# Hybrid transformer block: gated recurrence, top-k sparse attention, squared-ReLU feed-forward

A Trainium2 kernel in Tile, and a series of changes to it. Each change is traced through the code, then its result is given.

The kernel runs one block over 512 tokens of width 1024: an indexer picks 128 keys per query, a convolution and gated recurrence form one branch, sixteen attention heads the other, and a gated merge and a squared-ReLU feed-forward follow. Each fp32 operand of a dense block is split into a high and a low F32R tile, so a block over 1024 input rows is 24 matmuls that accumulate in one PSUM tile of tag `acc`. `Feed` decides at build time in which order instructions are emitted: it advances `fd.now` by the estimated time of each matmul, runs a callback when its time has come, and otherwise takes one step of the first job in `dense`. All matmuls and transposes stay in that order through `tc.keep_in_program_order`, while Tile adds the waits between the engines and hands out slots. Most [128, 512] tiles share tag `a` of the `act` pool, and the `lru`, `attn` and `ff` pools follow one another in the remaining SBUF.

## The inputs

The reference program's inputs, by name, type and shape:

~~~text
x: float32 [1, 512, 1024]
norm1_w: float32 [1, 1024]
w_in: float32 [1, 1024, 6216]
conv_w: float32 [1, 4, 1024]
conv_b: float32 [1, 1024]
rg_wa: float32 [1, 16, 64, 64]
rg_ba: float32 [1, 1024]
rg_wx: float32 [1, 16, 64, 64]
rg_bx: float32 [1, 1024]
rg_lambda: float32 [1, 1024]
q_norm_w: float32 [1, 64]
k_norm_w: float32 [1, 64]
idx_k_norm_w: float32 [1, 64]
w_o_rnn: float32 [1, 1024, 1024]
w_o_attn: float32 [1, 1024, 1024]
gate_b: float32 [1, 2, 1024]
w_out: float32 [1, 1024, 1024]
norm2_w: float32 [1, 1024]
w_ff_in: float32 [1, 1024, 4096]
w_ff_out: float32 [1, 4096, 1024]
~~~

## The kernel

This version passes the check below.

~~~python
import heapq
from collections import deque
from contextlib import ExitStack
import numpy as np
import concourse.bass as bass
import concourse.tile as tile
from concourse import bacc, mybir
from concourse.bass_utils import run_bass_kernel_spmd
from concourse.masks import make_identity
F32 = mybir.dt.float32
F32R = mybir.dt.float32r
AF = mybir.ActivationFunctionType
ALU = mybir.AluOpType
PSUM = bass.MemoryType.PSUM
D = 1024
T = 512
KT = 8
NT = 4
HD = 64
IDXH = 8
DFF = 4096
EPS = 1e-6
TOPK = 128
IDX_SCALE = (64 ** -0.5) * (IDXH ** -0.5)
HIDDEN = -2.0e38
TAKEN = -3.0e38
MASKED = -1.0e30
V_N1, V_CW, V_CB, V_BA, V_BX, V_LAM, V_GB, V_N2, V_END = 0, 8, 40, 48, 56, 64, 72, 88, 96
LAT_IK, LAT_K, LAT_CONV, LAT_Q, LAT_SM, LAT_PT = 6000, 8000, 7000, 5000, 2500, 2500
IDX_DT, SEL_DT, ATT_DT = 1200, 1600, 2500
class Feed:
    def __init__(self):
        self.now = 0.0
        self.heap = []
        self.dense = deque()
        self.n = 0
    def later(self, delay, fn):
        self.n += 1
        heapq.heappush(self.heap, (self.now + delay, self.n, fn))
    def run(self):
        while self.heap or self.dense:
            if self.heap and self.heap[0][0] <= self.now:
                heapq.heappop(self.heap)[2]()
            elif self.dense:
                job = self.dense.popleft()
                if next(job, self) is not self:
                    self.dense.appendleft(job)
            else:
                self.now = self.heap[0][0]
def build(tc, out, xT, w_x, w_iq, w_vi, w_k, w_q, w_or, w_oa, w_o, w_f1, w_f2, w_bd, vec, nw):
    nc = tc.nc
    act, dve, pool, pe = nc.scalar, nc.vector, nc.gpsimd, nc.tensor
    st = ExitStack()
    sb = st.enter_context(tc.tile_pool(name="const", bufs=1))
    stg = st.enter_context(tc.tile_pool(name="stg", bufs=3))
    ab = st.enter_context(tc.tile_pool(name="act", bufs=66))
    ps = st.enter_context(tc.tile_pool(name="ps", bufs=4, space=PSUM))
    fd = Feed()
    later, dense = fd.later, fd.dense
    serial = [0]
    def name(p):
        serial[0] += 1
        return f"{p}{serial[0]}"
    def A(dt=F32, p="a", src=None, tag="a"):
        t_ = (src or ab).tile([128, 512], dt, tag=tag, name=name(p))
        return t_
    def P(tag="acc", bufs=4):
        t_ = ps.tile([128, 512], F32, tag=tag, bufs=bufs, name=name("ps"))
        return t_
    def small(n, p):
        t_ = sb.tile([128, n], F32, tag=name(p), name=name(p))
        return t_
    def f(t_):
        return t_.bitcast(F32)
    def mm(o, a, b, first, last):
        tc.keep_in_program_order(pe.matmul(o, lhsT=a, rhs=b, start=first, stop=last))
        fd.now += max(o.shape[-1], 256) / 2.4 + 3
    def mm3(o, a, b, first, last):
        mm(o, a[0], b[0], first, False)
        mm(o, a[0], b[1], False, False)
        mm(o, a[1], b[0], False, last)
    def flip(o, a):
        tc.keep_in_program_order(pe.transpose(o, f(a), ident))
        fd.now += 110
    def unit(src, n=1024, eng=None):
        raw = stg.tile([128, 1024], F32, tag="raw", name=name("raw"))
        nc.sync.dma_start(raw[:, :n], src)
        h = stg.tile([128, 1024], F32R, tag="wh", name=name("wh"))
        l = stg.tile([128, 1024], F32R, tag="wl", name=name("wl"))
        act.copy(h[:, :n], raw[:, :n])
        (eng or dve).tensor_tensor(l[:, :n], raw[:, :n], f(h)[:, :n], op=ALU.subtract)
        return h, l
    def block(src, x, done, eng=None):
        def job():
            o = P()
            for i, s_ in enumerate(src):
                u = unit(s_, eng=eng)
                for k in range(KT):
                    s = slice(k * 128, (k + 1) * 128)
                    mm3(o, (u[0][:, s], u[1][:, s]), x[8 * i + k], i == 0 and k == 0, i == len(src) - 1 and k == KT - 1)
                    yield
            done(o)
        dense.append(job())
    def split(src, p="s", eng=None, src_pool=None, tag="a"):
        h = A(F32R, p + "h", src_pool, tag)
        l = A(F32R, p + "l", src_pool, tag)
        act.copy(h, src)
        (eng or dve).tensor_tensor(l, src, f(h), op=ALU.subtract)
        return h, l
    def transposes(blocks, lo, p):
        tp = P("T", 2)
        for j, b in enumerate(blocks):
            flip(tp[:, lo + j * 128:lo + (j + 1) * 128], b)
        o = A(F32R, p)
        act.copy(o[:, lo:lo + 128 * len(blocks)], tp[:, lo:lo + 128 * len(blocks)])
        return o
    def tok(t):
        return slice(t * 128, (t + 1) * 128)
    def vcol(c):
        return vt[:, c:c + 1]
    xr, xw, xn = [], [], []
    vt = sb.tile([128, V_END], F32, tag="vt", name="vt")
    nwt = sb.tile([128, 192], F32, tag="nwt", name="nwt")
    ident = sb.tile([128, 128], F32, tag="ident", name="ident")
    ones = sb.tile([128, 128], F32, tag="ones", name="ones")
    mhalf = sb.tile([128, 16], F32, tag="mhalf", name="mhalf")
    sacc = A(p="sacc")
    def load_x(k):
        r_ = A(p="xr")
        nc.sync.dma_start(r_, xT[k])
        if k == 0:
            nc.sync.dma_start(vt, vec)
        xr.append(r_)
    def split_x(k):
        h = A(F32R, "xwh")
        l = A(F32R, "xwl")
        act.activation(h, xr[k], AF.Copy, scale=vcol(V_N1 + k))
        dve.scalar_tensor_tensor(l, xr[k], vcol(V_N1 + k), f(h), op0=ALU.mult, op1=ALU.subtract)
        xw.append((h, l))
    def square_x(k):
        if k == 0:
            act.activation(sacc, xr[k], AF.Square)
        else:
            sq = A(p="sq")
            act.activation(sq, xr[k], AF.Square)
            pool.tensor_tensor(sacc, sacc, sq, op=ALU.add)
    rstd = small(4, "rstd")
    rstd2 = small(4, "rstd2")
    rb = A(p="rb")
    def statistics():
        st_ps = P("T", 2)
        for t in range(NT):
            mm(st_ps[:, t:t + 1], sacc[:, tok(t)], ones[:, 0:1], True, True)
        dve.tensor_scalar(rstd, st_ps[:, 0:4], 1.0 / D, EPS, op0=ALU.mult, op1=ALU.add)
        pool.tensor_tensor(rstd, rstd, mhalf[:, :4], op=ALU.pow)
        dg = A(p="dg")
        for t in range(NT):
            pool.tensor_scalar(dg[:, tok(t)], ident, rstd[:, t:t + 1], 1.0, op0=ALU.mult, op1=ALU.mult)
        pool.tensor_tensor(rstd2, rstd, rstd, op=ALU.mult)
        def spread():
            rb_ps = P("T", 2)
            mm(rb_ps, ones, dg, True, True)
            fd.now += 640
            act.copy(rb, rb_ps)
            for k in range(KT):
                dve.scalar_tensor_tensor(xr[k], xr[k], vcol(V_N1 + k), rb, op0=ALU.mult, op1=ALU.mult)
                xn.append(split(xr[k], "xn", pool))
        later(4500, spread)
    iqs, iqT, iks, ikT, iwc, vst, kT = [], [], [], [], [], [], []
    ksh, ksl = [], []
    wqk = small(64, "wqk")
    def iq_job():
        o = [P() for _ in range(3)]
        for u in range(4):
            load_x(2 * u)
            load_x(2 * u + 1)
            w = unit(w_iq[u])
            if u == 0:
                make_identity(nc, ident)
                pool.memset(ones, 1.0)
                pool.memset(mhalf, -0.5)
            for kk in range(2):
                k = 2 * u + kk
                split_x(k)
                s = slice(kk * 512, kk * 512 + 512)
                for i in range(3):
                    ts_ = tok(i + 1)
                    mm3(o[i], (xw[k][0][:, ts_], xw[k][1][:, ts_]), (w[0][:, s], w[1][:, s]), k == 0, k == KT - 1)
                    yield
                square_x(k)
        nc.sync.dma_start(nwt, nw)
        for i in range(3):
            pair = []
            for hf in range(2):
                t_ = A(F32R, "iqs")
                v = t_.rearrange("p (n s d) -> p n s d", n=4, s=2)
                src = o[i][:, hf * 256:(hf + 1) * 256].rearrange("p (n d) -> p n d", n=4)
                act.copy(v[:, :, 0, :], src)
                dve.tensor_tensor(v[:, :, 1, :], src, f(v[:, :, 0, :]), op=ALU.subtract)
                pair.append(t_)
            iqs.append(pair)
        for h in range(IDXH):
            later(5500 + 700 * h, lambda h=h: iqT.append(transposes(
                [iqs[i][h // 4][:, tok(h % 4)] for i in range(3)], 128, "iqT")))
        later(2500, statistics)
    def norm_coef(ssq, n, t, p):
        c = small(n, p)
        dve.tensor_scalar(c, ssq, rstd2[:, t:t + 1], 1.0 / HD, op0=ALU.mult, op1=ALU.mult)
        pool.tensor_scalar(c, c, 1.0, EPS, op0=ALU.mult, op1=ALU.add)
        pool.tensor_tensor(c, c, mhalf[:, :n], op=ALU.pow)
        pool.tensor_scalar(c, c, rstd[:, t:t + 1], 1.0, op0=ALU.mult, op1=ALU.mult)
        return c
    def vi_evac(t, vps):
        vn = A(p="vn")
        act.activation(vn[:, :256], vps[:, 0:256], AF.Copy, scale=rstd[:, t:t + 1])
        ikn = vn[:, 256:320]
        sq = vn[:, 320:384]
        ssq = small(1, "ssq")
        act.activation(sq, vps[:, 256:320], AF.Square, accum_out=ssq)
        c = norm_coef(ssq, 1, t, "cik")
        dve.scalar_tensor_tensor(ikn, vps[:, 256:320], c, nwt[:, 128:192], op0=ALU.mult, op1=ALU.mult)
        wt_ = small(8, "iw")
        dve.tensor_scalar(wt_, vps[:, 320:328], rstd2[:, t:t + 1], IDX_SCALE, op0=ALU.mult, op1=ALU.mult)
        iwc.append(wt_)
        vs = A(F32R, "vs")
        v = vs.rearrange("p (n s d) -> p n s d", n=4, s=2)
        vnv = vn[:, 0:256].rearrange("p (n d) -> p n d", n=4)
        act.copy(v[:, :, 0, :], vnv)
        dve.tensor_tensor(v[:, :, 1, :], vnv, f(v[:, :, 0, :]), op=ALU.subtract)
        vst.append(vs)
        ik = A(F32R, "iks")
        for r in range(2):
            act.copy(ik[:, r * 64:(r + 1) * 64], ikn)
        for r in range(2):
            dve.tensor_tensor(ik[:, 128 + r * 64:192 + r * 64], ikn, f(ik[:, 0:64]), op=ALU.subtract)
        iks.append(ik)
    def k_evac(t, kps):
        kn = A(p="kn")
        kv = kn[:, 0:256].rearrange("p (n d) -> p n d", n=4)
        sq = kn[:, 256:512]
        act.activation(sq, kps[:, :256], AF.Square)
        ssq = small(4, "kssq")
        dve.reduce_sum(ssq, sq.rearrange("p (n d) -> p n d", n=4), axis=mybir.AxisListType.X)
        c = norm_coef(ssq, 4, t, "ck")
        for g in range(4):
            dve.scalar_tensor_tensor(kn[:, g * 64:(g + 1) * 64], kps[:, g * 64:(g + 1) * 64], c[:, g:g + 1], wqk,
                                     op0=ALU.mult, op1=ALU.mult)
        hh = A(F32R, "ksh")
        ll = A(F32R, "ksl")
        hv = hh.rearrange("p (n s d) -> p n s d", n=4, s=2)
        lv = ll.rearrange("p (n s d) -> p n s d", n=4, s=2)
        for r in range(2):
            act.copy(hv[:, :, r, :], kv)
            dve.tensor_tensor(lv[:, :, r, :], kv, f(hv[:, :, 0, :]), op=ALU.subtract)
        ksh.append(hh)
        ksl.append(ll)
    def natural(pieces, per, n, x, evac, eng=None):
        def job():
            w = [unit(p_, p_.shape[-1], eng) for p_ in pieces]
            for t in range(NT):
                o = P()
                for k in range(KT):
                    s = slice((k % per) * n, (k % per) * n + n)
                    u = w[k // per]
                    mm3(o[:, :n], (x[k][0][:, tok(t)], x[k][1][:, tok(t)]), (u[0][:, s], u[1][:, s]), k == 0, k == KT - 1)
                    yield
                evac(t, o)
        return job()
    def vi_done():
        dve.tensor_tensor(wqk, nwt[:, 0:64], nwt[:, 64:128], op=ALU.mult)
        for s in range(2):
            later(LAT_IK + 600 * s, lambda s=s: ikT.append(
                transposes([iks[t][:, s * 128:(s + 1) * 128] for t in range(NT)], 0, "ikT")))
        later(LAT_IK + 2500, lambda: index_scores(0))
    def k_done():
        for g in range(4):
            for x_ in range(2):
                def go(g=g, x_=x_):
                    src = (ksh, ksl)[x_]
                    kT.append(transposes([src[t][:, tok(g)] for t in range(NT)], 0, "kT"))
                later(LAT_K + 1500 * (2 * g + x_), go)
    def then(fn):
        def job():
            fn()
            return
            yield
        dense.append(job())
    scores = [None] + [A(p="score") for _ in range(3)]
    b0 = sb.tile([128, 128], F32, tag="bias0", name="bias0")
    bias = [b0, None, None, None]
    def index_scores(i):
        h, t = i // 3, 1 + i % 3
        nk = 128 * (t + 1)
        sp_ = P("S", 2)
        mm(sp_[:, :nk], iqT[h][:, tok(t)], ikT[0][:, :nk], True, False)
        mm(sp_[:, :nk], iqT[h][:, tok(t)], ikT[1][:, :nk], False, True)
        rel = A(p="rel")
        act.activation(rel[:, :nk], sp_[:, :nk], AF.Relu)
        if h == 0:
            dve.tensor_scalar(scores[t][:, :nk], rel[:, :nk], iwc[t][:, 0:1], None, op0=ALU.mult)
        else:
            dve.scalar_tensor_tensor(scores[t][:, :nk], rel[:, :nk], iwc[t][:, h:h + 1], scores[t][:, :nk],
                                     op0=ALU.mult, op1=ALU.add)
        if i < 3 * IDXH - 1:
            later(IDX_DT, lambda: index_scores(i + 1))
        else:
            for t in range(1, NT):
                pool.memset(scores[t][0:64, 128 * t + 64:128 * t + 128], HIDDEN)
            pool.memset(b0, 0.0)
            pool.memset(b0[0:64, 64:128], MASKED)
            later(IDX_DT, lambda: selection(1, 0))
    m8 = [small(8, "m8") for _ in range(NT)]
    def selection(t, r):
        nk = 128 * (t + 1)
        dve.max(m8[t], scores[t][:, :nk])
        dve.match_replace(scores[t][:, :nk], m8[t], scores[t][:, :nk], TAKEN)
        if r < TOPK // 8 - 1:
            later(SEL_DT, lambda: selection(t, r + 1))
            return
        dve.tensor_scalar(scores[t][:, :nk], scores[t][:, :nk], TAKEN, MASKED, op0=ALU.not_equal, op1=ALU.mult)
        bias[t] = scores[t]
        if t < NT - 1:
            later(SEL_DT, lambda: selection(t + 1, 0))
        else:
            ready("selection")
    c_th = small(8, "cth")
    c_ex = small(8, "cex")
    def softplus():
        lam = vt[:, V_LAM:V_LAM + 8]
        la = small(8, "la")
        sp = small(8, "sp")
        z = small(8, "z")
        z2 = small(8, "z2")
        dve.tensor_scalar(sp, lam, -1.0, None, op0=ALU.mult)
        dve.tensor_tensor(la, lam, sp, op=ALU.min)
        act.activation(la, la, AF.Exp)
        dve.tensor_scalar(z, la, 2.0, None, op0=ALU.add)
        dve.reciprocal(z, z)
        dve.tensor_tensor(z, z, la, op=ALU.mult)
        dve.tensor_tensor(z2, z, z, op=ALU.mult)
        dve.tensor_scalar(la, z2, 2.0 / 19, 2.0 / 17, op0=ALU.mult, op1=ALU.add)
        for n in range(15, 0, -2):
            dve.tensor_tensor(la, la, z2, op=ALU.mult)
            dve.tensor_scalar(la, la, 2.0 / n, None, op0=ALU.add)
        dve.tensor_tensor(la, la, z, op=ALU.mult)
        dve.scalar_tensor_tensor(sp, sp, 0.0, la, op0=ALU.max, op1=ALU.add)
        dve.tensor_scalar(c_th, sp, 4.0, None, op0=ALU.mult)
        dve.tensor_scalar(c_ex, sp, -8.0, None, op0=ALU.mult)
    lst = ExitStack()
    lb = lst.enter_context(tc.tile_pool(name="lru", bufs=20))
    L = lambda p, dt=F32: A(dt, p, lb, "l")
    bd = []
    xc, xcs, ri, ii, hs, y = {}, {}, {}, {}, {}, [None] * KT
    def load_gates():
        for j in range(2):
            raw = stg.tile([128, 1024], F32, tag="raw", name=name("raw"))
            nc.sync.dma_start(raw, w_bd[j])
            bd.append([split(raw[:, i * 512:(i + 1) * 512], "bd") for i in range(2)])
    def conv(c, o):
        xs = lb.tile([128, 516], F32, tag="xs", bufs=2, name=name("xs"))
        pool.memset(xs[:, 0:3], 0.0)
        act.copy(xs[:, 3:515], o)
        a = L("xc")
        act.activation(a, o, AF.Identity, bias=vcol(V_CB + c), scale=vcol(V_CW + 24 + c))
        for j in range(3):
            dve.scalar_tensor_tensor(a, xs[:, j:j + 512], vcol(V_CW + 8 * j + c), a, op0=ALU.mult, op1=ALU.add)
        xc[c] = a
        xcs[c] = split(a, "xc", None, lb, "l")
        later(LAT_CONV, lambda: gates(c))
    def gates(c):
        s = tok(c % 4)
        for j, (dst, vb) in enumerate(((ri, V_BA), (ii, V_BX))):
            o = P()
            w = bd[j][c // 4]
            mm3(o, (w[0][:, s], w[1][:, s]), xcs[c], True, True)
            t_ = L("gate")
            act.activation(t_, o, AF.Sigmoid, bias=vcol(vb + c))
            dst[c] = t_
        if c % 4 == 3:
            recur(c // 4)
    def recur(quad):
        cs = range(4 * quad, 4 * quad + 4)
        for c in cs:
            t2 = L("t2")
            act.activation(t2, ri[c], AF.Tanh, scale=c_th[:, c:c + 1])
            act.activation(ri[c], ri[c], AF.Exp, scale=c_ex[:, c:c + 1])
            dve.scalar_tensor_tensor(t2, ri[c], 1.0, t2, op0=ALU.add, op1=ALU.mult)
            pool.tensor_scalar(ri[c], t2, -1.0, 1.0, op0=ALU.mult, op1=ALU.add)
            dve.scalar_tensor_tensor(t2, t2, 2.0, t2, op0=ALU.subtract, op1=ALU.mult)
            pool.tensor_tensor(xc[c], xc[c], ii[c], op=ALU.mult)
            ii[c] = t2
        for c in cs:
            act.activation(ii[c], ii[c], AF.Sqrt, scale=-1.0)
            pool.tensor_tensor(xc[c], xc[c], ii[c], op=ALU.mult)
            dve.tensor_tensor_scan(xc[c], ri[c], xc[c], 0.0, op0=ALU.mult, op1=ALU.add)
            hs[c] = xc[c]
    def gelu(c, o):
        t_ = L("gelu")
        act.activation(t_, o, AF.Gelu_apprx_tanh)
        def go():
            if c not in hs:
                later(500, go)
                return
            dve.tensor_tensor(hs[c], hs[c], t_, op=ALU.mult)
            y[c] = split(hs[c], "y")
        go()
    m0, g1 = [None] * KT, [None] * KT
    def gate0(c, o):
        g_ = A(p="m0")
        act.activation(g_, o, AF.Sigmoid, bias=vcol(V_GB + c))
        m0[c] = g_
    def rnn_out(c, o):
        dve.tensor_tensor(m0[c], m0[c], o, op=ALU.mult)
    def gate1(c, o):
        g_ = A(p="g1")
        act.activation(g_, o, AF.Identity, bias=vcol(V_GB + 8 + c))
        g1[c] = g_
    ya = [None] * KT
    qs, qT = {}, {}
    at = None
    started = set()
    def ready(what):
        started.add(what)
        if {"selection", "q0"} <= started:
            later(0, lambda: head(0))
    def q_evac(g):
        def evac(t, o):
            qn = at.tile([128, 512], F32, tag="qn", name=name("qn"))
            act.activation(qn[:, 256:512], o[:, :256], AF.Square)
            c = small(4, "cq")
            dve.reduce_sum(c, qn[:, 256:512].rearrange("p (n d) -> p n d", n=4), axis=mybir.AxisListType.X)
            dve.tensor_scalar(c, c, 1.0 / HD, EPS, op0=ALU.mult, op1=ALU.add)
            pool.tensor_tensor(c, c, mhalf[:, :4], op=ALU.pow)
            for j in range(4):
                dve.tensor_scalar(qn[:, j * 64:(j + 1) * 64], o[:, j * 64:(j + 1) * 64], c[:, j:j + 1], None,
                                  op0=ALU.mult)
            q_ = A(F32R, "qs")
            v = q_.rearrange("p (n s d) -> p n s d", n=4, s=2)
            qv = qn[:, 0:256].rearrange("p (n d) -> p n d", n=4)
            act.copy(v[:, :, 0, :], qv)
            dve.tensor_tensor(v[:, :, 1, :], qv, f(v[:, :, 0, :]), op=ALU.subtract)
            qs[g, t] = q_
        return evac
    def q_flip(g):
        for j in range(4):
            def go(j=j):
                qT[4 * g + j] = transposes([qs[g, t][:, tok(j)] for t in range(NT)], 0, "qT")
                if j == 3 and g == 0:
                    later(2000, lambda: ready("q0"))
            later(LAT_Q + 800 * j, go)
    def start_q(g):
        dense.appendleft(natural([w_q[g, u] for u in range(2)], 4, 256, xn, q_evac(g)))
        nonlocal_job = dense[0]
        def chain():
            yield from nonlocal_job
            q_flip(g)
        dense[0] = chain()
    yt = {}
    def head(h):
        pth = at.tile([128, 2048], F32R, tag="pth", name=name("pth"))
        ptl = at.tile([128, 2048], F32R, tag="ptl", name=name("ptl"))
        g = h // 4
        if h % 4 == 0 and g < 3:
            start_q(g + 1)
        def score(t):
            nk = 128 * (t + 1)
            sp_ = P("S", 2)
            q_ = qT[h][:, tok(t)]
            mm(sp_[:, :nk], q_, kT[2 * g][:, :nk], True, False)
            mm(sp_[:, :nk], q_, kT[2 * g + 1][:, :nk], False, True)
            sm = at.tile([128, 512], F32, tag="sm", bufs=3, name=name("sm"))
            st_ = at.tile([128, 4], F32, tag="st", bufs=6, name=name("st"))
            dve.tensor_tensor_reduce(sm[:, :nk], sp_[:, :nk], bias[t][:, :nk], -0.125, 3.0e38, ALU.add, ALU.min,
                                     st_[:, 0:1])
            act.activation(sm[:, :nk], sm[:, :nk], AF.Exp, bias=st_[:, 0:1], scale=-1.0, accum_out=st_[:, 1:2])
            dve.reciprocal(st_[:, 2:3], st_[:, 1:2])
            pool.tensor_scalar(sm[:, :nk], sm[:, :nk], st_[:, 2:3], 1.0, op0=ALU.mult, op1=ALU.mult)
            later(LAT_SM + 4 * nk, lambda: probs(t, sm))
            if t < NT - 1:
                later(ATT_DT * (0.4 + 0.15 * (t + 1) * 2), lambda: score(t + 1))
            elif h < 15:
                later(ATT_DT, lambda: head(h + 1))
        def probs(t, sm):
            nk = 128 * (t + 1)
            tp = P("T", 2)
            for j in range(t + 1):
                flip(tp[:, tok(j)], sm[:, tok(j)])
            src = tp[:, :nk].rearrange("p (j q) -> p j q", j=t + 1)
            dh = pth.rearrange("p (j q) -> p j q", j=NT)[:, 0:t + 1, tok(t)]
            dl = ptl.rearrange("p (j q) -> p j q", j=NT)[:, 0:t + 1, tok(t)]
            act.copy(dh, src)
            dve.tensor_tensor(dl, src, f(dh), op=ALU.subtract)
            if t == NT - 1:
                later(LAT_PT, value)
        def value():
            o = P()
            for j in range(NT):
                v = vst[j][:, tok(g)]
                for i, pt in enumerate((pth, ptl)):
                    mm(o[:, 128 * j:512], v, pt[:, 640 * j:512 * j + 512], j == 0 and i == 0, j == NT - 1 and i == 1)
            if h % 2 == 0:
                yt[h // 2] = A(p="yt")
            y_ = yt[h // 2]
            lo, hi = slice(0, 64), slice(64, 128)
            mine, other = (lo, hi) if h % 2 == 0 else (hi, lo)
            act.copy(y_[mine], o[other])
            dve.tensor_tensor(y_[mine], o[mine], y_[mine], op=ALU.add)
            if h % 2 == 1:
                ya[h // 2] = split(y_, "ya")
            if h == 15:
                for c in range(KT):
                    act.activation(g1[c], g1[c], AF.Sigmoid)
        score(0)
    dense.append(iq_job())
    dense.append(natural([w_vi[:, u * 984:min(u * 984 + 984, 2624)] for u in range(3)], 3, 328, xw, vi_evac))
    then(vi_done)
    dense.append(natural([w_k[u] for u in range(2)], 4, 256, xw, k_evac))
    then(k_done)
    then(softplus)
    then(load_gates)
    for quad in range(2):
        for c in range(4 * quad, 4 * quad + 4):
            block([w_x[c]], xn, lambda o, c=c: conv(c, o))
        for c in range(4 * quad, 4 * quad + 4):
            block([w_x[8 + c]], xn, lambda o, c=c: gelu(c, o), pool)
    for c in range(KT):
        block([w_x[16 + c]], xn, lambda o, c=c: gate0(c, o), pool)
    first = len(dense)
    def open_attention():
        nonlocal at
        lst.close()
        at = ast.enter_context(tc.tile_pool(name="attn", bufs=2))
        start_q(0)
    ast = ExitStack()
    then(open_attention)
    for c in range(KT):
        block([w_or[c]], y, lambda o, c=c: rnn_out(c, o))
    for c in range(KT):
        block([w_x[24 + c]], xn, lambda o, c=c: gate1(c, o))
    fd.run()
    ast.close()
    fst = ExitStack()
    fb = fst.enter_context(tc.tile_pool(name="ff", bufs=22))
    mg, x2, x2w, hid = [], [], [], []
    sacc2 = A(None or F32, "sacc", fb, "f")
    rb2 = A(F32, "rb2", fb, "f")
    def merge(c, o):
        dve.tensor_tensor(g1[c], g1[c], o, op=ALU.mult)
        dve.tensor_tensor(m0[c], m0[c], g1[c], op=ALU.add)
        mg.append(split(m0[c], "mg"))
    def residual(c, o):
        r_ = x2[c]
        dve.tensor_tensor(r_, r_, o, op=ALU.add)
        h = A(F32R, "x2h")
        l = A(F32R, "x2l")
        act.activation(h, r_, AF.Copy, scale=vcol(V_N2 + c))
        dve.scalar_tensor_tensor(l, r_, vcol(V_N2 + c), f(h), op0=ALU.mult, op1=ALU.subtract)
        x2w.append((h, l))
        if c == 0:
            act.activation(sacc2, r_, AF.Square)
        else:
            sq = A(p="sq")
            act.activation(sq, r_, AF.Square)
            pool.tensor_tensor(sacc2, sacc2, sq, op=ALU.add)
        if c == KT - 1:
            later(12000, mean2)
    def mean2():
        ss_ps = P("T", 2)
        mm(ss_ps, ones, sacc2, True, True)
        dve.tensor_scalar(rb2, ss_ps, 1.0 / D, EPS, op0=ALU.mult, op1=ALU.add)
        dve.reciprocal(rb2, rb2)
    def hidden(n, o):
        r_ = A(p="rel")
        act.activation(r_, o, AF.Relu)
        pool.tensor_tensor(r_, r_, r_, op=ALU.mult)
        h = A(F32R, "hh", fb, "f") if n < 11 else A(F32R, "hh")
        l = A(F32R, "hl")
        act.copy(h, r_)
        dve.tensor_tensor(l, r_, f(h), op=ALU.subtract)
        hid.append((h, l))
    def finish(c, o):
        y_ = stg.tile([128, 512], F32, tag="out", bufs=2, name=name("out"))
        dve.tensor_tensor(y_, o, rb2, op=ALU.mult)
        dve.tensor_tensor(y_, y_, x2[c], op=ALU.add)
        nc.sync.dma_start(out[c], y_)
    for c in range(KT):
        r_ = A(F32, "x2", fb, "f")
        nc.sync.dma_start(r_, xT[c])
        x2.append(r_)
    for c in range(KT):
        block([w_oa[c]], ya, lambda o, c=c: merge(c, o))
    for c in range(KT):
        block([w_o[c]], mg, lambda o, c=c: residual(c, o))
    for n in range(DFF // 128):
        block([w_f1[n]], x2w, lambda o, n=n: hidden(n, o))
    for c in range(KT):
        block([w_f2[c, u] for u in range(4)], hid, lambda o, c=c: finish(c, o))
    fd.run()
    fst.close()
    st.close()
def pack(inputs):
    a = {k: np.asarray(v) for k, v in inputs.items()}
    w = a["w_in"][0]
    def cols(m):
        n = m.shape[1] // 128
        return m.reshape(KT, 128, n, 128).transpose(2, 1, 0, 3).reshape(n, 128, 1024)
    def rows(m, per):
        n = m.shape[1]
        return m.reshape(KT // per, per, 128, n).transpose(0, 2, 1, 3).reshape(KT // per, 128, per * n)
    def chan(m):
        return m.reshape(-1, 128).T
    bd = np.zeros((2, 128, 8, 128), np.float32)
    for j, key in enumerate(("rg_wa", "rg_wx")):
        m = a[key][0].reshape(8, 2, 64, 64)
        for s in range(2):
            bd[j, s * 64:(s + 1) * 64, :, s * 64:(s + 1) * 64] = m[:, s].transpose(1, 0, 2)
    p = {
        "xT": a["x"][0].T.reshape(KT, 128, T),
        "w_x": cols(np.concatenate([w[:, 0:2048], w[:, 4168:6216]], axis=1)),
        "w_iq": rows(w[:, 3584:4096], 2),
        "w_vi": rows(np.concatenate([w[:, 3328:3584], w[:, 4096:4168]], axis=1), 8)[0],
        "w_k": rows(w[:, 3072:3328], 4),
        "w_q": np.stack([rows(w[:, 2048 + 256 * g:2304 + 256 * g], 4) for g in range(4)]),
        "w_or": cols(a["w_o_rnn"][0]),
        "w_oa": cols(a["w_o_attn"][0]),
        "w_o": cols(a["w_out"][0]),
        "w_f1": cols(a["w_ff_in"][0]),
        "w_f2": a["w_ff_out"][0].reshape(4, KT, 128, 8, 128).transpose(3, 0, 2, 1, 4).reshape(8, 4, 128, 1024),
        "w_bd": bd.reshape(2, 128, 1024),
        "vec": np.concatenate([chan(a[k][0]) for k in (
            "norm1_w", "conv_w", "conv_b", "rg_ba", "rg_bx", "rg_lambda", "gate_b", "norm2_w")], axis=1),
        "nw": np.broadcast_to(np.concatenate([a[k][0] for k in ("q_norm_w", "k_norm_w", "idx_k_norm_w")]), (128, 192)),
    }
    return {k: np.ascontiguousarray(v) for k, v in p.items()}
def kernel(**inputs):
    arrays = pack(inputs)
    nc = bacc.Bacc("TRN2", target_bir_lowering=False, num_devices=1, dynamic_dma_scratch_size=1024)
    aps = {k: nc.dram_tensor(k, v.shape, mybir.dt.from_np(v.dtype), kind="ExternalInput").ap() for k, v in arrays.items()}
    out = nc.dram_tensor("out", (KT, 128, T), F32, kind="ExternalOutput").ap()
    with tile.TileContext(nc) as tc:
        build(tc, out, **aps)
    r = run_bass_kernel_spmd(nc, [arrays], core_ids=[0])
    return np.ascontiguousarray(np.asarray(r.results[0]["out"]).reshape(D, T).T)[None]
~~~

## The check

Each version is built for the chip and then run in the instruction-level simulator with its race detector on. The run must end, and the outputs must be finite and agree with the reference within bounds. A version can fail by a data race (a PSUM bank conflict among them), a semaphore race, a deadlock, NaN or inf, wrong values, a read of memory that it has not written, or a refusal by the build. The simulator fills memory that was never written with NaN and refuses most reads of bytes that still belong to an earlier tile. Tile gives a tile its slot at its first write; tiles of one tag take their slots in the order in which the code first writes them, while other ready work may be reordered; a deadlock over slots is found when the kernel is built.

## Change 1, to the kernel above

This one passes the check and is taken as given; a later change starts from it.

~~~diff
--- before.py
+++ after.py
@@ -27,7 +27,7 @@
 MASKED = -1.0e30
 V_N1, V_CW, V_CB, V_BA, V_BX, V_LAM, V_GB, V_N2, V_END = 0, 8, 40, 48, 56, 64, 72, 88, 96
 LAT_IK, LAT_K, LAT_CONV, LAT_Q, LAT_SM, LAT_PT = 6000, 8000, 7000, 5000, 2500, 2500
-IDX_DT, SEL_DT, ATT_DT = 1200, 1600, 2500
+IDX_DT, SEL_DT, ATT_DT = 1200, 1400, 2000
 class Feed:
     def __init__(self):
         self.now = 0.0
@@ -53,7 +53,7 @@
     st = ExitStack()
     sb = st.enter_context(tc.tile_pool(name="const", bufs=1))
     stg = st.enter_context(tc.tile_pool(name="stg", bufs=3))
-    ab = st.enter_context(tc.tile_pool(name="act", bufs=66))
+    ab = st.enter_context(tc.tile_pool(name="act", bufs=72))
     ps = st.enter_context(tc.tile_pool(name="ps", bufs=4, space=PSUM))
     fd = Feed()
     later, dense = fd.later, fd.dense
@@ -83,7 +83,7 @@
         tc.keep_in_program_order(pe.transpose(o, f(a), ident))
         fd.now += 110
     def unit(src, n=1024, eng=None):
-        raw = stg.tile([128, 1024], F32, tag="raw", name=name("raw"))
+        raw = stg.tile([128, 1024], F32, tag="raw", bufs=2, name=name("raw"))
         nc.sync.dma_start(raw[:, :n], src)
         h = stg.tile([128, 1024], F32R, tag="wh", name=name("wh"))
         l = stg.tile([128, 1024], F32R, tag="wl", name=name("wl"))
@@ -347,13 +347,13 @@
         dve.tensor_scalar(c_th, sp, 4.0, None, op0=ALU.mult)
         dve.tensor_scalar(c_ex, sp, -8.0, None, op0=ALU.mult)
     lst = ExitStack()
-    lb = lst.enter_context(tc.tile_pool(name="lru", bufs=20))
+    lb = lst.enter_context(tc.tile_pool(name="lru", bufs=17))
     L = lambda p, dt=F32: A(dt, p, lb, "l")
     bd = []
     xc, xcs, ri, ii, hs, y = {}, {}, {}, {}, {}, [None] * KT
     def load_gates():
         for j in range(2):
-            raw = stg.tile([128, 1024], F32, tag="raw", name=name("raw"))
+            raw = stg.tile([128, 1024], F32, tag="raw", bufs=2, name=name("raw"))
             nc.sync.dma_start(raw, w_bd[j])
             bd.append([split(raw[:, i * 512:(i + 1) * 512], "bd") for i in range(2)])
     def conv(c, o):
@@ -413,11 +413,10 @@
         dve.tensor_tensor(m0[c], m0[c], o, op=ALU.mult)
     def gate1(c, o):
         g_ = A(p="g1")
-        act.activation(g_, o, AF.Identity, bias=vcol(V_GB + 8 + c))
+        act.activation(g_, o, AF.Sigmoid if "attended" in started else AF.Identity, bias=vcol(V_GB + 8 + c))
         g1[c] = g_
     ya = [None] * KT
     qs, qT = {}, {}
-    at = None
     started = set()
     def ready(what):
         started.add(what)
@@ -457,10 +456,10 @@
         dense[0] = chain()
     yt = {}
     def head(h):
-        pth = at.tile([128, 2048], F32R, tag="pth", name=name("pth"))
-        ptl = at.tile([128, 2048], F32R, tag="ptl", name=name("ptl"))
+        pth = at.tile([128, 1664], F32R, tag="pth", name=name("pth"))
+        ptl = at.tile([128, 1664], F32R, tag="ptl", name=name("ptl"))
         g = h // 4
-        if h % 4 == 0 and g < 3:
+        if h % 4 == 1 and g < 3:
             start_q(g + 1)
         def score(t):
             nk = 128 * (t + 1)
@@ -486,8 +485,8 @@
             for j in range(t + 1):
                 flip(tp[:, tok(j)], sm[:, tok(j)])
             src = tp[:, :nk].rearrange("p (j q) -> p j q", j=t + 1)
-            dh = pth.rearrange("p (j q) -> p j q", j=NT)[:, 0:t + 1, tok(t)]
-            dl = ptl.rearrange("p (j q) -> p j q", j=NT)[:, 0:t + 1, tok(t)]
+            dh = pth.rearrange("p (b q) -> p b q", b=13)[:, t:4 * t + 1:3, :]
+            dl = ptl.rearrange("p (b q) -> p b q", b=13)[:, t:4 * t + 1:3, :]
             act.copy(dh, src)
             dve.tensor_tensor(dl, src, f(dh), op=ALU.subtract)
             if t == NT - 1:
@@ -497,7 +496,7 @@
             for j in range(NT):
                 v = vst[j][:, tok(g)]
                 for i, pt in enumerate((pth, ptl)):
-                    mm(o[:, 128 * j:512], v, pt[:, 640 * j:512 * j + 512], j == 0 and i == 0, j == NT - 1 and i == 1)
+                    mm(o[:, 128 * j:512], v, pt[:, 512 * j:384 * j + 512], j == 0 and i == 0, j == NT - 1 and i == 1)
             if h % 2 == 0:
                 yt[h // 2] = A(p="yt")
             y_ = yt[h // 2]
@@ -508,8 +507,10 @@
             if h % 2 == 1:
                 ya[h // 2] = split(y_, "ya")
             if h == 15:
-                for c in range(KT):
-                    act.activation(g1[c], g1[c], AF.Sigmoid)
+                started.add("attended")
+                for g_ in g1:
+                    if g_ is not None:
+                        act.activation(g_, g_, AF.Sigmoid)
         score(0)
     dense.append(iq_job())
     dense.append(natural([w_vi[:, u * 984:min(u * 984 + 984, 2624)] for u in range(3)], 3, 328, xw, vi_evac))
@@ -523,16 +524,17 @@
             block([w_x[c]], xn, lambda o, c=c: conv(c, o))
         for c in range(4 * quad, 4 * quad + 4):
             block([w_x[8 + c]], xn, lambda o, c=c: gelu(c, o), pool)
-    for c in range(KT):
-        block([w_x[16 + c]], xn, lambda o, c=c: gate0(c, o), pool)
-    first = len(dense)
+    ast = ExitStack()
+    at = None
     def open_attention():
         nonlocal at
+        assert all(y)
         lst.close()
         at = ast.enter_context(tc.tile_pool(name="attn", bufs=2))
         start_q(0)
-    ast = ExitStack()
     then(open_attention)
+    for c in range(KT):
+        block([w_x[16 + c]], xn, lambda o, c=c: gate0(c, o), pool)
     for c in range(KT):
         block([w_or[c]], y, lambda o, c=c: rnn_out(c, o))
     for c in range(KT):
@@ -540,7 +542,7 @@
     fd.run()
     ast.close()
     fst = ExitStack()
-    fb = fst.enter_context(tc.tile_pool(name="ff", bufs=22))
+    fb = fst.enter_context(tc.tile_pool(name="ff", bufs=19))
     mg, x2, x2w, hid = [], [], [], []
     sacc2 = A(None or F32, "sacc", fb, "f")
     rb2 = A(F32, "rb2", fb, "f")
@@ -573,13 +575,13 @@
         r_ = A(p="rel")
         act.activation(r_, o, AF.Relu)
         pool.tensor_tensor(r_, r_, r_, op=ALU.mult)
-        h = A(F32R, "hh", fb, "f") if n < 11 else A(F32R, "hh")
+        h = A(F32R, "hh", fb, "f") if n < 9 else A(F32R, "hh")
         l = A(F32R, "hl")
         act.copy(h, r_)
         dve.tensor_tensor(l, r_, f(h), op=ALU.subtract)
         hid.append((h, l))
     def finish(c, o):
-        y_ = stg.tile([128, 512], F32, tag="out", bufs=2, name=name("out"))
+        y_ = A(p="out")
         dve.tensor_tensor(y_, o, rb2, op=ALU.mult)
         dve.tensor_tensor(y_, y_, x2[c], op=ALU.add)
         nc.sync.dma_start(out[c], y_)
~~~

## Change 2, to the kernel above

~~~diff
--- before.py
+++ after.py
@@ -573,13 +573,13 @@
         r_ = A(p="rel")
         act.activation(r_, o, AF.Relu)
         pool.tensor_tensor(r_, r_, r_, op=ALU.mult)
-        h = A(F32R, "hh", fb, "f") if n < 11 else A(F32R, "hh")
+        h = A(F32R, "hh", fb, "f") if n < 9 else A(F32R, "hh")
         l = A(F32R, "hl")
         act.copy(h, r_)
         dve.tensor_tensor(l, r_, f(h), op=ALU.subtract)
         hid.append((h, l))
     def finish(c, o):
-        y_ = stg.tile([128, 512], F32, tag="out", bufs=2, name=name("out"))
+        y_ = A(p="out")
         dve.tensor_tensor(y_, o, rb2, op=ALU.mult)
         dve.tensor_tensor(y_, y_, x2[c], op=ALU.add)
         nc.sync.dma_start(out[c], y_)
~~~

The change takes two more `hh` tiles of `hidden` from `act` instead of `ff`, and takes the output tile of `finish` from `act` instead of `stg`. Two things are to be checked: whether the 66 `act` slots serve `hidden` while `x2w` is held until the last `w_f1` block, and whether each output tile in `finish` gets a slot while all of `hid` is still to be read.

`hidden` now takes `hh` from `act` for n = 9 to 31, 23 tiles, beside 32 `hl`; the 16 `x2w` tiles are last read by block 31. After n = 28, `act` holds 29 `hl`, 20 `hh` and 16 `x2w`: 65. The `rel` tile of n = 29 is the 66th, and its Relu frees that block's `acc` tile; its `hh` must wait.

What frees slots is block 31, and the matmuls of blocks 30 and 31 need no new slot of `act`. They take `raw`, `wh` and `wl` from `stg` and two of the four `acc` tiles. Their copies are other ready work, in other tags, so they pass the waiting copy. Their matmuls follow block 29 in program order and depend on no `hid` tile. As they finish, 16 slots return and n = 29 to 31 complete.

`finish` starts with `x2w` and every `rel` gone: 23 + 32 = 55 slots are held by `hid` through the last `w_f2` block. Eight output tiles raise that to 63 of 66, even if no store has ended. In `ff`, 8 `x2`, `sacc2`, `rb2` and 9 `hh` use 19 of 22.

Verdict: it passes the check.

Result: the version passed the check.

## Change 3, on top of change 1

~~~diff
--- before.py
+++ after.py
@@ -27,7 +27,7 @@
 MASKED = -1.0e30
 V_N1, V_CW, V_CB, V_BA, V_BX, V_LAM, V_GB, V_N2, V_END = 0, 8, 40, 48, 56, 64, 72, 88, 96
 LAT_IK, LAT_K, LAT_CONV, LAT_Q, LAT_SM, LAT_PT = 6000, 8000, 7000, 5000, 2500, 2500
-IDX_DT, SEL_DT, ATT_DT = 1200, 1400, 2000
+IDX_DT, SEL_DT, ATT_DT = 1200, 1600, 2500
 class Feed:
     def __init__(self):
         self.now = 0.0
~~~

The change sets `SEL_DT` back to 1600 and `ATT_DT` back to 2500, so the selection rounds and attention heads are emitted further apart among the dense blocks. Two things are to be checked: whether the 72 `act` slots cover the tiles live together at the new interleaving, and whether `qT[h]` is filled before `score` of each head reads it.

While attention runs, `act` holds 16 `xn`, 16 `y`, 8 `m0`, 3 scores and 4 `vst`: 47 at most, whatever the delays. `head(4g + 1)` starts group g + 1, after the last score of head 4g, so at most three `qT` of the current group remain. With 8 − 2g `kT`, the largest case is head 4g + 1 finished: 4g + 2 `ya`, 1 `yt`, 2 `qT`, 4 `qs` and 4 new `qT`. That gives 68 + 2g, and 72 for g = 2. After the last `w_or` block, 8 `g1` replace 16 `y`. No interleaving asks for a 73rd slot.

Three heads separate `head(4g + 1)` from `head(4g + 4)`, each 1750 + 2500 + 3250 + 2500 of delay and 1197 of score matmuls: 33591 units. `start_q` puts its job first in `dense`: 96 matmuls of 110 are 10528, and three heads charge some 10500 beside it. The transposes are due 5000 to 7400 after it and cost 4 × 440. Together that is near 30200, inside 33591 even with one dense step of 649 more, so each `qT[h]` exists when read. For group 0, `ready("q0")` comes 2000 after the last transposes.

Verdict: it passes the check.

Result: the version passed the check.

## Change 4, on top of change 2

~~~diff
--- before.py
+++ after.py
@@ -27,7 +27,7 @@
 MASKED = -1.0e30
 V_N1, V_CW, V_CB, V_BA, V_BX, V_LAM, V_GB, V_N2, V_END = 0, 8, 40, 48, 56, 64, 72, 88, 96
 LAT_IK, LAT_K, LAT_CONV, LAT_Q, LAT_SM, LAT_PT = 6000, 8000, 7000, 5000, 2500, 2500
-IDX_DT, SEL_DT, ATT_DT = 1200, 1600, 2500
+IDX_DT, SEL_DT, ATT_DT = 1200, 1400, 2000
 class Feed:
     def __init__(self):
         self.now = 0.0
@@ -413,11 +413,10 @@
         dve.tensor_tensor(m0[c], m0[c], o, op=ALU.mult)
     def gate1(c, o):
         g_ = A(p="g1")
-        act.activation(g_, o, AF.Identity, bias=vcol(V_GB + 8 + c))
+        act.activation(g_, o, AF.Sigmoid if "attended" in started else AF.Identity, bias=vcol(V_GB + 8 + c))
         g1[c] = g_
     ya = [None] * KT
     qs, qT = {}, {}
-    at = None
     started = set()
     def ready(what):
         started.add(what)
@@ -508,8 +507,10 @@
             if h % 2 == 1:
                 ya[h // 2] = split(y_, "ya")
             if h == 15:
-                for c in range(KT):
-                    act.activation(g1[c], g1[c], AF.Sigmoid)
+                started.add("attended")
+                for g_ in g1:
+                    if g_ is not None:
+                        act.activation(g_, g_, AF.Sigmoid)
         score(0)
     dense.append(iq_job())
     dense.append(natural([w_vi[:, u * 984:min(u * 984 + 984, 2624)] for u in range(3)], 3, 328, xw, vi_evac))
@@ -523,16 +524,17 @@
             block([w_x[c]], xn, lambda o, c=c: conv(c, o))
         for c in range(4 * quad, 4 * quad + 4):
             block([w_x[8 + c]], xn, lambda o, c=c: gelu(c, o), pool)
-    for c in range(KT):
-        block([w_x[16 + c]], xn, lambda o, c=c: gate0(c, o), pool)
-    first = len(dense)
+    ast = ExitStack()
+    at = None
     def open_attention():
         nonlocal at
+        assert all(y)
         lst.close()
         at = ast.enter_context(tc.tile_pool(name="attn", bufs=2))
         start_q(0)
-    ast = ExitStack()
     then(open_attention)
+    for c in range(KT):
+        block([w_x[16 + c]], xn, lambda o, c=c: gate0(c, o), pool)
     for c in range(KT):
         block([w_or[c]], y, lambda o, c=c: rnn_out(c, o))
     for c in range(KT):
~~~

The change shortens `SEL_DT` and `ATT_DT`, opens attention before the `gate0` blocks, and lets `gate1` apply Sigmoid itself once head 15 has finished. Two things are to be checked: whether every `g1` tile receives Sigmoid exactly once before `merge`, and whether the 66 `act` slots cover `xn`, `y`, `m0`, `ya`, `qs` and `qT` while attention runs beside `gate0` and `rnn_out`.

`value` of head 15 adds "attended" and applies Sigmoid to each `g1` tile that exists; a `gate1` emitted later finds "attended" and applies Sigmoid itself. An earlier one wrote Identity and is in the loop. Each tile gets Sigmoid once before `merge`.

A head's delays now sum to 8000 units; `probs` and `value` take some 2300 of them, and the waits for a dense step to end add about 1000, which leaves about 1.3 blocks of 5192. Two blocks precede `head(0)`; eight heads give about ten, less four for two query jobs. By `head(8)` the eight `gate0` blocks are out, while the last `w_or`, the sixteenth, is not. Group 3's job and `LAT_Q` take two more heads, so its transposes follow head 9's scores and precede its `value`. Live are 16 `xn`, 16 `y`, 8 `m0`, 3 scores, 4 `vst`, 4 `kT`, 8 `ya`, 1 `yt`, 2 `qT` for heads 10 and 11, and 4 `qs`: 66 of 66.

`qT[12]` finds no slot. Its source and that of `qT[13]`, behind it in tag order, keep both `T` tiles, so the next transpose cannot start. Program order holds behind it the scores that free `qT`, the transposes that free `qs` and the last `w_or` block that frees `y`. No slot returns.

Verdict: it deadlocks.

Result: the version deadlocked.

~~~text
DeadlockException: Deadlock detected!
Tile qT823_3738 (needed by I-3739, InstTensorCopy from kernel.py::115) is waiting for a slot of tag 'a' of pool 'act' (bufs=66); all of that tag's slots are held by kT267_1024, kT271_1037, kT273_1047, kT285_1082, m0476_2165, m0487_2227, m0568_2591, m0588_2682, m0607_2761, m0686_3137, m0725_3284, m0744_3372, qT704_3191, qT707_3205, qs770_3474, qs785_3550, qs796_3605, qs809_3672, score10_78, score11_79, score9_77, vs136_483, vs148_534, vs158_579, vs95_353, xnh105_405, xnh107_410, xnh109_415, xnh111_420, xnh113_425, xnh115_430, xnh117_435, xnh119_440, xnl106_406, xnl108_411, xnl110_416, xnl112_42 [cut]
Tile wh897_4057 (needed by I-4059, InstTensorCopy from kernel.py::90) is waiting for a slot of tag 'wh' of pool 'stg' (bufs=3); all of that tag's slots are held by wh837_3785, wh857_3872, wh876_3965.
[cut]
~~~
